# A change to a kernel

A Trainium2 kernel in Tile. Each change is traced through the code before it is run; then its result is given, and at the end why.

## The inputs

From the reference program:

~~~python
D_MODEL = 2048
BATCH = 1
SEQ = 512
DEPTH = 1
DEC_BATCH = 8
DEC_SEQ = 1
PAST_LEN = 4096
PAGE_SIZE = 128
MIX_WIDTH = D_MODEL
DN_WIDTH = MIX_WIDTH // 2
DN_HEADS = 8
DN_HEAD_DIM = DN_WIDTH // DN_HEADS
CONV_W = 4
CHUNK = 64
POOL_WIDTH = MIX_WIDTH - DN_WIDTH
POOL_WINDOWS = (2, 4, 8, 16)
N_POOL_GROUPS = len(POOL_WINDOWS)
POOL_GROUP = POOL_WIDTH // N_POOL_GROUPS
POOL_BUF = max(POOL_WINDOWS) - 1
D_FF = -(-8 * D_MODEL // (3 * 256)) * 256
IN_COLS = 4 * DN_WIDTH + 2 * DN_HEADS + POOL_WIDTH
EPS = 1e-6
kernel_name = "hymba_gdn_pool_decoder_step"
_drawn_inputs = setup_inputs
def setup_inputs(seed: int = 0) -> dict:
    key = jax.random.key(seed)
    ks = jax.random.split(key, 20)
    f32 = jnp.float32
    def nrm(k, shape, scale):
        return jax.random.normal(k, shape, f32) * scale
    x_prompt = nrm(ks[0], (BATCH, SEQ, D_MODEL), 1.0)
    x_sample = nrm(ks[1], (DEC_BATCH, DEC_SEQ, D_MODEL), 1.0)
    state_delta = nrm(ks[2], (DEPTH, DEC_BATCH, DN_HEADS, DN_HEAD_DIM, DN_HEAD_DIM), DN_HEAD_DIM ** -0.5)
    state_conv = nrm(ks[3], (DEPTH, DEC_BATCH, CONV_W - 1, 3 * DN_WIDTH), 1.0)
    state_pool = nrm(ks[4], (DEPTH, DEC_BATCH, POOL_BUF, POOL_WIDTH), 1.0)
    norm_mix = 1.0 + nrm(ks[5], (DEPTH, D_MODEL), 0.02)
    w_in = nrm(ks[6], (DEPTH, D_MODEL, IN_COLS), D_MODEL ** -0.5)
    conv_w = nrm(ks[7], (DEPTH, CONV_W, 3 * DN_WIDTH), CONV_W ** -0.5)
    a_log = jnp.log(jax.random.uniform(ks[8], (DEPTH, DN_HEADS), f32, 1.0, 16.0))
    dt = jnp.exp(jax.random.uniform(ks[9], (DEPTH, DN_HEADS), f32, math.log(1e-3), math.log(1e-1)))
    dt_bias = dt + jnp.log(-jnp.expm1(-dt))
    dn_norm = 1.0 + nrm(ks[10], (DEPTH, DN_HEAD_DIM), 0.02)
    w_pool = nrm(ks[11], (DEPTH, N_POOL_GROUPS, POOL_GROUP, POOL_GROUP), POOL_GROUP ** -0.5)
    pool_scale = 1.0 + nrm(ks[12], (DEPTH, POOL_WIDTH), 0.1)
    w_out = nrm(ks[13], (DEPTH, MIX_WIDTH, D_MODEL), (2 * DEPTH * MIX_WIDTH) ** -0.5)
    norm_ffn = 1.0 + nrm(ks[14], (DEPTH, D_MODEL), 0.02)
    w_gate_up = nrm(ks[15], (DEPTH, D_MODEL, 2 * D_FF), D_MODEL ** -0.5)
    w_down = nrm(ks[16], (DEPTH, D_FF, D_MODEL), (2 * DEPTH * D_FF) ** -0.5)
    norm_final = 1.0 + nrm(ks[17], (D_MODEL,), 0.02)
    return {"x_prompt": x_prompt, "x_sample": x_sample,
            "state_delta": state_delta, "state_conv": state_conv, "state_pool": state_pool,
            "norm_mix": norm_mix, "w_in": w_in, "conv_w": conv_w, "a_log": a_log,
            "dt_bias": dt_bias, "dn_norm": dn_norm, "w_pool": w_pool, "pool_scale": pool_scale,
            "w_out": w_out, "norm_ffn": norm_ffn, "w_gate_up": w_gate_up, "w_down": w_down,
            "norm_final": norm_final}
def setup_inputs(seed=0):
    import zlib
    import numpy as np
    out = dict(_drawn_inputs(seed))
    spreads = {}
    factors = {'dn_norm': 8.0, 'norm_ffn': 5.457, 'norm_final': 2.816}
    for name, (base, spread) in spreads.items():
        noise = np.random.default_rng([zlib.crc32(name.encode()), seed]).standard_normal(out[name].shape)
        drawn = base * np.exp(spread * noise) if base else spread * noise
        out[name] = __import__('jax').numpy.asarray(drawn.astype(out[name].dtype))
    for name, factor in factors.items():
        out[name] = (out[name] * factor).astype(out[name].dtype)
    return out
~~~

## The kernel

This version passes the check below. Parts that the changes do not touch are left out, as marked.

~~~python
from contextlib import ExitStack
import concourse.bass as bass
import concourse.tile as tile
from concourse import mybir
from concourse._compat import with_exitstack
from concourse.masks import make_identity
F32 = mybir.dt.float32
F32R = mybir.dt.float32r
I32 = mybir.dt.int32
AF = mybir.ActivationFunctionType
ALU = mybir.AluOpType
AX = mybir.AxisListType
PSUM = bass.MemoryType.PSUM
DRAM = bass.MemoryType.DRAM
P = 128
D = 2048
KT = D // P
NB = 8
SEQ = 512
NTOK = NB + SEQ
H = 8
NCH = 4
FF = 5632
FT = FF // P
# ... lines 25 to 27 left out
HALF = NTOK // 2
FP = FT // 2
SIZES = (7, 7, 8)
HG = 8
# ... lines 32 to 37 left out
class Weave:
    def __init__(self):
        self.tracks, self.wait, self.now = ([], [], [], []), [0] * 4, 0
    def add(self, task, track=0, delay=0):
        self.tracks[track].append((task, self.now + delay))
    def step(self):
# ... lines 44 to 56 left out
def decoder_kernel(ctx, tc, x_prompt, x_sample, state_delta, state_conv, state_pool, norm_mix, w_in,
# ... lines 58 to 61 left out
    te, act, dve, pool, sp = nc.tensor, nc.scalar, nc.vector, nc.gpsimd, nc.sync
    const = ctx.enter_context(tc.tile_pool(name="const", bufs=1))
    dram = ctx.enter_context(tc.tile_pool(name="dram", bufs=1, space=DRAM))
    ps_mm = ctx.enter_context(tc.tile_pool(name="ps_mm", bufs=3, space=PSUM))
    ps_dn = ctx.enter_context(tc.tile_pool(name="ps_dn", bufs=5, space=PSUM))
    wpl = ctx.enter_context(tc.tile_pool(name="wpl", bufs=3))
    xs_ = ExitStack()
    xpl = xs_.enter_context(tc.tile_pool(name="xpl", bufs=1))
    mpl = ctx.enter_context(tc.tile_pool(name="mpl", bufs=1, side="right"))
# ... lines 71 to 92 left out
    mixa = mpl.tile([P, 8, NTOK], F32, name="mixa")
    mixb = mpl.tile([P, 8, NTOK], F32, name="mixb")
    mix = [mixa[:, k, :] for k in range(8)] + [mixb[:, k, :] for k in range(8)]
# ... lines 96 to 99 left out
    a_d = dram.tile([FP, P, 8, HALF], F32, name="a_d")
    weave = Weave()
    def granule(view, k0, n, mcols, parts=None):
        raw = wpl.tile([P, HG * P], F32, tag="raw", name="raw")
        hi = wpl.tile([P, HG * P], F32R, tag="hi", name="hi")
        lo = wpl.tile([P, HG * P], F32R, tag="lo", name="lo")
        f = n * mcols
        def load(ks=slice(0, n)):
            sp.dma_start(raw[:, :f].rearrange("p (k c) -> p k c", k=n)[:, ks, :], view[:, k0 + ks.start:k0 + ks.stop, :])
        def cut(eng, r=slice(0, f)):
            if eng is act:
                act.copy(hi[:, r], raw[:, r])
            else:
                dve.tensor_tensor(lo[:, r], raw[:, r], hi[:, r].bitcast(F32), op=ALU.subtract)
# ... lines 114 to 122 left out
    def weights(view, K, parts=None):
# ... lines 124 to 127 left out
        for n in sizes:
            hi, lo = granule(view, k0, n, P, parts)
# ... lines 130 to 135 left out
    def step(acc, w, hi, lo, ci, k):
# ... lines 137 to 141 left out
    def product(w, hi, lo, evict, skew=SKEW):
# ... lines 143 to 160 left out
        dve.tensor_tensor(lo, src, hi.bitcast(F32), op=ALU.subtract)
    def part(hk, half, k0=0, k1=8):
        return (mixa, mixb)[hk][:, k0:k1, HALF * half:HALF * half + HALF]
    def subtract(dst, a, b):
# ... lines 165 to 214 left out
    with tc.tile_pool(name="ph0", bufs=2) as ph0, tc.high_priority(offset=10 * AHEAD), tc.manual_schedule():
# ... lines 216 to 225 left out
        def square_sums(ti, eng, cols=slice(0, D), j=0):
            src, out = xts[ti][:, cols], ss0[:, 2 * ti + j:2 * ti + j + 1]
# ... lines 228 to 247 left out
        class Block:
# ... lines 249 to 254 left out
            def turn(self, ts=(0, 1)):
                if 0 in ts:
                    self.pt = pst()
                for kk in range(2):
                    for t in ts:
                        c = 256 * kk + P * t
                        te.transpose(self.pt[:, c:c + P],
                                     xts[1 + 2 * self.ci + t][:, (self.k + kk) * P:(self.k + kk + 1) * P], ident)
            def fetch(self, eng):
                pt = self.pt.rearrange("p (k c) -> p k c", k=2)
                if eng is act:
                    act.copy(self.raw, pt)
                else:
                    dve.tensor_copy(self.raw, pt)
            def high(self):
                for kk in range(2):
                    act.activation(self.hi[:, kk, :], self.raw[:, kk, :], AF.Copy, scale=nmix(self.k + kk))
            def low(self):
                for kk in range(2):
                    dve.scalar_tensor_tensor(self.lo[:, kk, :], self.raw[:, kk, :], nmix(self.k + kk),
                                             self.hi[:, kk, :].bitcast(F32), op0=ALU.mult, op1=ALU.subtract)
# ... lines 276 to 280 left out
        raw3 = wpl.tile([P, HG * P], F32, tag="raw", name="raw")
        hi3, lo3 = (ph0.tile([P, HG * P], F32R, name=f"{x}3", bufs=1) for x in ("hi", "lo"))
# ... lines 283 to 310 left out
        def first(ci, j):
# ... lines 312 to 431 left out
    with ExitStack() as p1:
# ... lines 433 to 435 left out
        def d1tile(tag, shape, name, dtype=F32):
            return (pre if tag == "ext" else d1).tile(shape, dtype, tag=tag, name=name, bufs=BUFS[tag])
        def scratch(*tags):
            width = {"nb": 1024, "u": 1024}
# ... lines 440 to 634 left out
        def query_rows(h, qT):
# ... lines 636 to 639 left out
            rows = d.rearrange("(i p) (j f) -> j p i f", p=32, j=4)
# ... lines 641 to 643 left out
        def output_columns(h, on):
# ... lines 645 to 649 left out
            rows = d.rearrange("c (i p) (j q) -> j p (c i) q", p=32, q=32)
# ... lines 651 to 719 left out
        def delta(h, qT, vT):
# ... lines 721 to 760 left out
            S = None
            for c in range(NCH):
# ... lines 763 to 779 left out
                S2 = d1tile("S", [P, P], "S")
# ... lines 781 to 786 left out
                S = S2
# ... lines 788 to 813 left out
        def sample_norms():
# ... lines 815 to 842 left out
            for ut in utfs:
                uf = ut.rearrange("p a c j -> p (a c j)")
                pool.memset(uf, 0.0)
                for half in range(2):
                    j, z = len(smp["cols"]), uf[:, 512 * half:512 * half + 512]
                    src = kqf[:, j:2 * H * 4:4, :]
# ... lines 849 to 902 left out
        def conv_out():
            for half in range(2):
                pt = pst()
                te.transpose(pt[:96, 0:P], ccs[:, 4 * half:4 * half + 4, :].rearrange("p b t -> p (b t)"), ident)
                st = d1tile("st", [P, P], "st")
# ... lines 908 to 914 left out
            st = d1tile("st", [P, P], "st")
# ... lines 916 to 924 left out
        def pool_tile(t, operands):
# ... lines 926 to 930 left out
            def evict(ci, c0, c1, acc):
# ... lines 932 to 934 left out
                else:
                    normed_out(pe0[:, 15 + 256:15 + 512], acc, 264, NTOK, 264)
# ... lines 937 to 940 left out
            while d < win:
                lo = 15 - (win - 2 * d)
                nxt = d1tile("g3", [P, 528], "pes")
                dve.tensor_tensor(nxt[:, lo:527], cur[:, lo:527], cur[:, lo - d:527 - d], op=ALU.add)
# ... lines 945 to 947 left out
            pw = d1tile("s2", [P, NTOK], "pw")
            dve.scalar_tensor_tensor(pw[:, NB:NTOK], cur[:, 15:527], 1.0 / win, pe0[:, 15:527],
                                     op0=ALU.mult, op1=ALU.subtract)
            dve.tensor_tensor(pw[:, 0:NB], spv[:, :, t], pcs[:, :, t], op=ALU.add)
            dve.scalar_tensor_tensor(pw[:, 0:NB], pw[:, 0:NB], 1.0 / win, pcs[:, :, t],
                                     op0=ALU.mult, op1=ALU.subtract)
            hi, lo = operands(t)
            split(hi, lo, pw)
        def pool_mix(gi, dh, dl):
            hi, lo = granule(wpv[:, gi], 0, 2, 256)
            yield 1
            for mo in range(2):
                w = [(hi[:, k, mo * P:(mo + 1) * P], lo[:, k, mo * P:(mo + 1) * P]) for k in range(2)]
                m = 8 + 2 * gi + mo
                for ci, (c0, c1) in enumerate(CHUNKS):
                    acc = {ci: pst()[:, :c1 - c0]}
                    for k in range(2):
                        step(acc, w, dh, dl, ci, k)
                    with tc.high_priority(offset=AHEAD):
                        act.activation(mix[m][:, c0:c1], acc[ci], AF.Copy, scale=pscale(m - 8))
                    yield 1
        def pool_out():
            pt = pst()
            te.transpose(pt[:64, 0:P], pcs.rearrange("p b t -> p (b t)"), ident)
            st = d1tile("st", [P, P], "st")
            dve.tensor_copy(st[:64, :], pt[:64, 0:P])
            for b in range(NB):
                act.dma_start(np_sample[0, b, 14, :].rearrange("(t p) -> t p", p=P), st[8 * b:8 * b + 8, :])
            yield 1
            pt = pst()
            te.transpose(pt[:120, 0:P], pcp.rearrange("p j t -> p (j t)"), ident)
            st = d1tile("st", [P, P], "st")
            dve.tensor_copy(st[:120, :], pt[:120, 0:P])
            sp.dma_start(np_prompt[0, 0].rearrange("j (t p) -> (j t) p", p=P), st[:120, :])
        def qv_tiles(h):
            utf = utfs[h % 2].rearrange("p a c j -> p (a c) j")
            for q in range(4):
                r = slice(32 * q, 32 * q + 32)
                sp.dma_start(utf[r, :, r], ud_d[h, q].rearrange("a c s j -> s (a c) j"))
# ... lines 987 to 993 left out
        for b in range(2):
            for h in range(4 * b, 4 * b + 4):
                qkv_tile(1, h, mixb[:, h % 4, 0:SEQ],
                         {0: ext_first, 1: ext_second}.get(h))
# ... lines 998 to 1012 left out
        def operands(t):
            gi = t // 2
            if gi not in splits:
                tags = ("ext", "ext") if gi == 3 else (("aq", "vs"), ("qts", "xt_"))[gi % 2]
                dh = [d1tile(x, [P, NTOK], "dh", F32R) for x in tags]
                dl = [d1tile("kd", [P, NTOK], "dl", F32R) for _ in range(2)]
# ... lines 1019 to 1025 left out
        order = [*range(8), 14, 15, 12, 13, 10, 11, 8, 9]
        subtract(part(0, 1), part(0, 1), part(0, 0))
        for k in order[:14]:
            split(xhk[k], xlk[k], mix[k])
        w = weights(w_out[0].rearrange("(k p) c -> p k c", p=P)[:, :, 8 * P:9 * P], KT)
        acc_out = [ps_mm.tile([P, HALF], F32, tag="mm", name="mm") for _ in range(3)]
        def step_out(i, half):
            k = order[i]
            (wh, wl), c = w[k], slice(HALF * half, HALF * half + HALF)
# ... lines 1035 to 1039 left out
        for i in range(KT + SKEW):
            if i == 14:
                weave.finish(1)
                for k in order[14:]:
                    split(xhk[k], xlk[k], mix[k])
# ... lines 1045 to 1048 left out
            weave.step()
        mixed_t3 = mixed(2, 8), mixed(0, 2)
    pres.close()
    c1s.close()
    def stacked(name, bufs=1, side="left"):
        stack = ExitStack()
        return stack, stack.enter_context(tc.tile_pool(name=name, bufs=bufs, side=side, reuse_waits="tile"))
    f12s, f12 = stacked("f12", side="right")
    def form_tiles(pool_, name):
        return tuple(pool_.tile([P, 8, HALF], F32R, name=name + x) for x in "hl")
    b11, b21 = form_tiles(f12, "b11"), form_tiles(f12, "b21")
    t4s, t4p = stacked("t4p", side="right")
    sc0s, sc0 = stacked("sc0", side="right")
    p2as, p2a = stacked("p2a", side="right")
    sqa = p2a.tile([P, NTOK], F32, name="sqa")
    rb2 = p2a.tile([P, NTOK], F32, name="rb2")
    p2s, p2 = stacked("p2", side="right")
    cm = p2.tile([P, 3, HALF], F32, name="cmo")
    wov = w_out[0].rearrange("(k p) c -> p k c", p=P)
    forms = {"B11": (xh[:, 0:8, 0:HALF], xl[:, 0:8, 0:HALF]), "B21": (xh[:, 8:16, 0:HALF], xl[:, 8:16, 0:HALF]),
             "B22": (xh[:, 8:16, HALF:], xl[:, 8:16, HALF:]), "T1": (xh[:, 0:8, HALF:], xl[:, 0:8, HALF:]),
             "T2": b11, "T3": b21, "T4": form_tiles(t4p, "t4o")}
    wgv = w_gate_up[0].rearrange("(k p) c -> p k c", p=P)
    FORM = {"M1": ("A11", "B11"), "M2": ("A12", "B21"), "M3": ("S4", "B22"), "M4": ("A22", "T4"),
# ... lines 1073 to 1082 stand in the diff
        t = t[:, :src.shape[1] * P]
        sp.dma_start(t.rearrange("p (k c) -> p k c", c=P), src)
        return t
    def cut_raw(raw, pool_=wpl):
        n = raw.shape[1]
        hi = pool_.tile([P, HG * P], F32R, tag="hi", name="hi")[:, :n]
        lo = pool_.tile([P, HG * P], F32R, tag="lo", name="lo")[:, :n]
        act.copy(hi, raw)
        dve.tensor_tensor(lo, raw, hi.bitcast(F32), op=ALU.subtract)
        return [x.rearrange("p (k c) -> p k c", c=P) for x in (hi, lo)]
    def passes(acc, w, form, start=True, stop=True, ks=None):
        (wh, wl), (xf, xg) = w, forms[form]
        for k in ks or range(wh.shape[1]):
            te.matmul(acc, wh[:, k, :], xf[:, k, :], start=start and k == 0, stop=False)
            te.matmul(acc, wh[:, k, :], xg[:, k, :], start=False, stop=False)
            te.matmul(acc, wl[:, k, :], xf[:, k, :], start=False, stop=stop and k == wh.shape[1] - 1)
# ... lines 1099 to 1108 stand in the diff
                             "S1": ("S2", "A11", "A11", ALU.add), "S4": ("A12", "S2", "A12", ALU.subtract)}[name]
            r[name] = r[dst]
            dve.tensor_tensor(r[name], r[a], r[b], op=op)
        def multiply(self, n):
            self.bank[n] = self.take()
            w, form = FORM[n]
            k0 = 0
            for k, task in self.between.get(n, ()):
                if k > k0:
                    passes(self.bank[n], self.w[w], form, stop=False, ks=range(k0, k))
                task()
                k0 = k
            passes(self.bank[n], self.w[w], form, ks=range(k0, self.w[w][0].shape[1]))
        def take(self):
            return pst()[:, :HALF]
        def combine(self, n):
            m1, u2, u3 = (cm[:, q, :] for q in range(3))
            b = self.bank
            if n == "M1":
                act.copy(m1, b[n])
            elif n == "M6":
                dve.tensor_tensor(u2, m1, b[n], op=ALU.add)
                dve.tensor_tensor(u3, u2, b["M7"], op=ALU.add)
                self.out(1, 0, u3, b["M4"])
            elif n == "M5":
                self.out(1, 1, u3, b[n])
                dve.tensor_tensor(u2, u2, b[n], op=ALU.add)
            elif n == "M2":
                self.out(0, 0, m1, b[n])
            elif n == "M3":
                self.out(0, 1, u2, b[n])
        def plain(self, hook):
            w = self.w
            a, (b0, *c) = [pst()[:, :HALF] for _ in range(2)], [pst()[:, :HALF] for _ in range(3)]
            passes(a[0], w["A11"], "B11")
            passes(a[1], w["A21"], "B11")
            hook(0)
            for i in range(2):
                act.copy(cm[:, i, :], a[i])
            passes(b0, w["A12"], "B21")
            passes(c[0], w["A11"], "T1", stop=False)
            self.cut("A22")
            hook(1)
            self.out(0, 0, cm[:, 0, :], b0)
            passes(c[1], w["A21"], "T1", stop=False)
            hook(2)
            passes(c[0], w["A12"], "B22", start=False)
            b1 = pst()[:, :HALF]
            passes(b1, w["A22"], "B21")
            hook(3)
            self.out(0, 1, cm[:, 0, :], c[0])
            self.out(1, 0, cm[:, 1, :], b1)
            passes(c[1], w["A22"], "B22", start=False)
            hook(4)
            self.out(1, 1, cm[:, 1, :], c[1])
    class LastPair(Pair):
        def __init__(self, view, to, done):
            super().__init__(view, None)
            self.to, self.done = to, done
        def take(self):
            return ps_mm.tile([P, HALF], F32, tag="mm", name="mm")
        def add(self, name):
            r = self.raw
            a, b, dst, op = {"S3": ("A11", "A21", "A21", ALU.subtract), "S2": ("A22", "S3", "S3", ALU.subtract),
                             "S1": ("S2", "A11", "A11", ALU.add), "S4": ("A12", "S2", "S2", ALU.subtract)}[name]
            r[name] = r[dst]
            dve.tensor_tensor(r[name], r[a], r[b], op=op)
        def combine(self, n):
            m1, u2, u3 = (cm[:, q, :] for q in range(3))
            p = self.bank[n]
            def add(x, a, b=None):
                dve.tensor_tensor(x, a, x if b is None else b, op=ALU.add)
            if n == "M1":
                act.copy(m1, p)
                add(self.to(0, 0), m1)
            elif n == "M7":
                add(u3, p, m1)
            elif n == "M6":
                add(u3, p)
                add(u2, p, m1)
                add(self.to(1, 1), u3)
                add(self.to(1, 0), u3)
            elif n == "M5":
                add(self.to(1, 1), p)
                self.done(1, 1)
                add(u2, p)
                add(self.to(0, 1), u2)
                self.done(None, 1)
            elif n == "M3":
                add(self.to(0, 1), p)
                self.done(0, 1)
            elif n == "M2":
                add(self.to(0, 0), p)
                self.done(0, 0)
            elif n == "M4":
# ... lines 1204 to 1210 stand in the diff
            j = i % 7
            hook(q, j)
            if q + 1 < len(pairs):
                swap = q + 2 == len(pairs) and order is FIRST
                name = {0: "A21", 2: "A11", 3: "A12" if swap else "A22", 4: "A22" if swap else "A12"}.get(j)
# ... lines 1216 to 1222 stand in the diff
            if name and (name != "S4" or lastly):
                p.cut(name, pool_)
            if name4 == "S4" or name4[:1] == "S" and lastly:
                p4.add(name4)
            pairs[q].multiply(n)
            pairs[q].combine(n)
            if name == "S4" and not lastly:
                p.cut(name, pool_)
    def gate_out(i, half, a, b):
        c = slice(HALF * half, HALF * half + HALF)
        dve.tensor_tensor(sg[:, i, c], a, b, op=ALU.add)
        act.activation(sg[:, i, c], sg[:, i, c], AF.Silu)
    def up_out(i, half, a, b):
        dve.tensor_tensor(quarters[:, 4 + 2 * i + half, :], a, b, op=ALU.add)
    def ffn_pair(fp, up):
        return Pair(lambda i, j: wgv[:, 8 * j:8 * j + 8, up * FF + (2 * fp + i) * P:up * FF + (2 * fp + i + 1) * P],
                    up_out if up else gate_out)
    gu = [ffn_pair(fp, up) for fp in range(FP) for up in range(2)]
    def gated(fp):
        dve.tensor_tensor(quarters[:, 0:4, :], quarters[:, 4:8, :],
                          sg.rearrange("p i (h c) -> p (i h) c", h=2), op=ALU.mult)
    def to_dram(fp):
        q = quarters
        pool.tensor_tensor(q[:, 4:8:2, :], q[:, 1:4:2, :], q[:, 0:2, :], op=ALU.subtract)
        pool.tensor_tensor(q[:, 5, :], q[:, 3, :], q[:, 4, :], op=ALU.subtract)
        pool.tensor_tensor(q[:, 7, :], q[:, 2, :], q[:, 5, :], op=ALU.subtract)
        pool.dma_start(a_d[fp], q)
    def sample_state(i):
        h, hf = divmod(i, 2)
        bs = slice(4 * hf, 4 * hf + 4)
# ... lines 1253 to 1258 left out
        yield
# ... lines 1260 to 1265 left out
        yield
    ctx.enter_context(tc.manual_schedule())
    def roots(half):
        pn = pst()
        for j, t0 in enumerate((0, P, HALF - P)):
# ... lines 1271 to 1278 left out
    def diagonals(rv):
        dg = p2a.tile([P, HALF], F32, tag="dg", name="dg", bufs=1)
        for j, (t0, n) in enumerate(((0, P), (P, P), (2 * P, HALF - 2 * P))):
            dve.tensor_scalar(dg[:, t0:t0 + n], ident[:, P - n:P], rv[:, j:j + 1], None, op0=ALU.mult)
        return dg
    def spread(half, dg):
        pb = pst()[:, :HALF]
        te.matmul(pb, ones, dg, start=True, stop=True)
        act.copy(rb2[:, HALF * half:HALF * half + HALF], pb)
# ... lines 1288 to 1294 left out
    def mix_t1(k0, k1, eng=dve):
        x = part(0, 0, k0, k1)
        eng.tensor_tensor(x, part(0, 1, k0, k1), x, op=ALU.subtract)
    def cut_form(name, src, k0=0, k1=8):
        hi, lo = forms[name]
        cuts = [slice(k, k + 2) for k in range(k0, k1, 2)]
        for r in cuts:
            act.copy(hi[:, r, :], src[:, r, :])
        for r in cuts:
            dve.tensor_tensor(lo[:, r, :], src[:, r, :], hi[:, r, :].bitcast(F32), op=ALU.subtract)
    clock, ready, weigh = [0], [], []
    def out_pair(m0):
        def out(i, half, a, b):
            x = mix[m0 + i][:, HALF * half:HALF * half + HALF]
            dve.tensor_tensor(x, x, a, op=ALU.add)
            dve.tensor_tensor(x, x, b, op=ALU.add)
            if half:
                ready.append((m0 + i, clock[0]))
        return Pair(lambda i, j: wov[:, 8 * j:8 * j + 8, (m0 + i) * P:(m0 + i + 1) * P], out)
    def squares_out(now=False):
        while ready and (now or ready[0][1] + 1 < clock[0]):
            m, _ = ready.pop(0)
            sq = p2.tile([P, NTOK], F32, tag="sq", name="sq")
            act.activation(sq, mix[m], AF.Square)
            pool.dma_start(h_d[m], mix[m])
            (dve if now else pool).tensor_tensor(sqa, sqa, sq, op=ALU.add)
            weigh.append((m, clock[0] + 3))
        while weigh and (now or weigh[0][1] <= clock[0]):
            m, _ = weigh.pop(0)
            act.activation(mix[m], mix[m], AF.Copy, scale=nffn(m))
    PAIRS = (10, 12, 0, 2, 4, 6)
    ops = [out_pair(m) for m in PAIRS]
    last = out_pair(KT - 2)
    r21o = fb[:, 6 * NTOK:6 * NTOK + HG * P]
    xr = p2.tile([P, NTOK], F32, name="xr")
    sp.dma_start(xr, xs_d[8])
    raw9 = [load_raw(wov[:, 8 * k:8 * k + 8, 9 * P:10 * P]) for k in range(2)]
    ops[0].load("A11")
    w9 = [cut_raw(raw9[0]), cut_raw(raw9[1], sc0)]
    ops[0].load("A22")
    ops[0].load("A12")
    for k0 in (0, 6):
        for x in ("T2", "T4"):
            cut_form(x, part(1, int(x == "T2")), k0, k0 + 2)
    for make in mixed_t3:
        make()
    ops[0].load("A21", r21o)
    pool.dma_start(mix[9], xs_d[9])
    acc9 = [pst()[:, :HALF] for _ in range(3)]
    def add9(*parts):
        for x, c in parts:
            dve.tensor_tensor(mix[9][:, halves[c]], mix[9][:, halves[c]], acc9[x], op=ALU.add)
    passes(acc9[0], w9[0], "B11")
    ops[0].cut("A11")
    for x in ("T2", "T4"):
        cut_form(x, part(1, int(x == "T2")), 2, 6)
    for m in (10, 11):
        pool.dma_start(mix[m], xs_d[m])
    ops[0].cut("A22")
    ops[0].add("S3")
    halves = slice(0, HALF), slice(HALF, NTOK)
    for c in halves:
        dve.tensor_tensor(xr[:, c], xr[:, c], acc_out[0], op=ALU.add)
    for half, c in enumerate(halves):
        dve.tensor_tensor(mix[8][:, c], xr[:, c], acc_out[1 + half], op=ALU.add)
# ... lines 1360 to 1391 left out
    def place(pair, name, hold):
        hi, lo = (hold.rearrange("p k c -> p (k c)")[:, j * HG * P:(j + 1) * HG * P] for j in range(2))
        raw = pair.raw[name]
        act.copy(hi, raw)
        dve.tensor_tensor(lo, raw, hi.bitcast(F32), op=ALU.subtract)
        pair.w[name] = [x.rearrange("p (k c) -> p k c", c=P) for x in (hi, lo)]
    def high(name, src, k):
        act.copy(forms[name][0][:, k:k + 2, :], src[:, k:k + 2, :])
    def low(name, src, k):
        hi, lo = forms[name]
        dve.tensor_tensor(lo[:, k:k + 2, :], src[:, k:k + 2, :], hi[:, k:k + 2, :].bitcast(F32), op=ALU.subtract)
    def stream(name, src, make, lag=1):
# ... lines 1404 to 1409 left out
    def minus(dst, a, b):
        def make(k):
            r = slice(k, k + 2)
            dve.tensor_tensor(dst[:, r, :], a[:, r, :], b[:, r, :], op=ALU.subtract)
        return make
    def add_to(i, half, acc):
        x = mix[KT - 2 + i][:, HALF * half:HALF * half + HALF]
        dve.tensor_tensor(x, x, acc, op=ALU.add)
    def finish(i, half, acc):
        c = slice(HALF * half, HALF * half + HALF)
        add_to(i, half, acc)
        sq = p2.tile([P, NTOK], F32, tag="sq", name="sq")[:, c]
        act.activation(sq, mix[KT - 2 + i][:, c], AF.Square)
        act.dma_start(h_d[KT - 2 + i][:, c], mix[KT - 2 + i][:, c])
# ... lines 1424 to 1426 left out
    last.cut("A12")
    gu[0].load("A21")
    passes(acc_a[0], w["A11"], "B11")
    last.cut("A22", sc0)
    gu[1].load("A11")
    passes(acc_a[1], w["A21"], "B11")
# ... lines 1433 to 1436 left out
    place(gu[0], "A11", forms["T4"][0])
    gu[1].load("A21")
    passes(acc_b[0], w["A12"], "B21")
    total(*finish(0, 0, acc_b[0]))
    place(gu[0], "A21", forms["T4"][1])
    gu[0].load("A12")
    passes(acc_b[1], w["A22"], "B21")
    total(*finish(1, 0, acc_b[1]))
    weighted(0)
    passes(acc_c[0], w["A11"], "T1", stop=False, ks=range(6))
    rv = roots(0)
    passes(acc_c[0], w["A11"], "T1", stop=False, ks=range(6, 8))
    passes(acc_c[1], w["A21"], "T1", stop=False, ks=range(5))
    spread(0, diagonals(rv))
    gu[1].cut("A11")
    gu[0].load("A22")
    passes(acc_c[1], w["A21"], "T1", stop=False, ks=range(5, 8))
    passes(acc_c[0], w["A12"], "B22", start=False)
    forms["B11"], held = b11, forms["T4"]
    stream("B11", part(0, 0), lambda k: normed(0, 0, k, k + 2))
    total(*finish(0, 1, acc_c[0]))
    passes(acc_c[1], w["A22"], "B22", start=False)
    total(*finish(1, 1, acc_c[1]))
    xs_.close()
    p2s.close()
    cms, cmp_ = stacked("cmp")
    cm = cmp_.tile([P, 3, HALF], F32, name="cm")
    sg = cmp_.tile([P, 2, NTOK], F32, name="sg")
    fls = {}
    for x in ("B22", "T1", "T2", "T3"):
        fls[x], fl = stacked("fl" + x)
        forms[x] = form_tiles(fl, x)
    forms["B21"] = b21
# ... lines 1470 to 1473 left out
    halves = slice(0, HALF), slice(HALF, NTOK)
    w0, w1 = gu[0].w, gu[1].w
    passes(a0[0], w0["A11"], "B11")
    passes(a0[1], w0["A21"], "B11", ks=range(2))
    rv = roots(1)
    gu[1].cut("A21")
    gu[1].load("A12")
# ... lines 1481 to 1485 left out
    passes(a0[1], w0["A21"], "B11", ks=range(2, 8))
    a1 = two()
    passes(a1[0], w1["A11"], "B11", ks=range(2))
    spread(1, dg)
    for k in range(0, 8, 2):
        high("B21", part(1, 0), k)
        low("B21", part(1, 0), k)
    gu[0].cut("A12")
    gu[1].load("A22")
    passes(a1[0], w1["A11"], "B11", ks=range(2, 8))
    for j in range(2):
        for c in halves:
            act.copy(sg[:, j, c], a0[j])
    gu[0].cut("A22", sc0)
    gu[2].load("A11")
    passes(a1[1], w1["A21"], "B11")
# ... lines 1502 to 1504 left out
    stream("T1", part(0, 0), t1)
    for j in range(2):
        act.copy(cm[:, j, :], a1[j])
    h0 = two()
    passes(h0[0], w0["A12"], "B21")
    passes(h0[1], w0["A22"], "B21")
    stream("B22", part(1, 1), lambda k: normed(1, 1, k, k + 2))
    for j in range(2):
        gate_out(j, 0, sg[:, j, halves[0]], h0[j])
    c1 = [ps_mm.tile([P, HALF], F32, tag="mm", name="mm"), pst()[:, :HALF]]
    for k in range(0, 8, 2):
        for acc, wk in zip(c0 + c1, (w0["A11"], w0["A21"], w1["A11"], w1["A21"])):
            passes(acc, wk, "T1", stop=False, ks=range(k, k + 2))
    stream("T3", part(0, 1), minus(part(0, 1), part(1, 1), part(0, 1)))
    gu[1].cut("A12")
    gu[2].load("A22")
    place(gu[1], "A22", held[0])
    passes(c0[0], w0["A12"], "B22", start=False)
    passes(c0[1], w0["A22"], "B22", start=False)
    stream("T2", part(1, 1), minus(part(1, 1), part(1, 1), part(0, 0)))
    gu[2].load("A21", mixa[:, 4:6, :].rearrange("p k c -> p (k c)")[:, 0:HG * P])
    gu[2].cut("A11")
    for j in range(2):
        gate_out(j, 1, sg[:, j, halves[1]], c0[j])
    h1 = two()
    passes(h1[0], w1["A12"], "B21")
    passes(c1[0], w1["A12"], "B22", start=False)
    passes(h1[1], w1["A22"], "B21")
    passes(c1[1], w1["A22"], "B22", start=False)
    p2as.close()
    sc0s.close()
    t4s.close()
    fls["T4"], fl = stacked("flT4")
    t4h = fl.tile([P, 8, HALF], F32R, name="T4h")
    flls, fll = stacked("fll", side="right")
    forms["T4"] = (t4h, fll.tile([P, 8, HALF], F32R, name="T4l"))
    stream("T4", part(1, 0), minus(part(1, 0), part(1, 0), part(1, 1)))
    gu[2].add("S3")
    up_out(0, 0, cm[:, 0, :], h1[0])
    gu[2].cut("A22")
    gu[2].load("A12")
    up_out(0, 1, cm[:, 0, :], c1[0])
    gu[2].cut("S3")
    gu[2].add("S2")
    up_out(1, 0, cm[:, 1, :], h1[1])
# ... lines 1550 to 1584 stand in the diff
            if not first:
                adding.append((sq[:, c0:c1], sq2[:, c0:c1]))
    late = {}
    def add_up(eng=dve, n=9):
        while adding and n:
            n -= 1
            sq, total = adding.pop(0)
            eng.tensor_tensor(total, total, sq, op=ALU.add)
    def down_pair(part_, mp):
        q0, q1 = sum(SIZES[:part_]), sum(SIZES[:part_ + 1])
        def view(i, j):
            return wdq[:, q0:q1, j, (2 * mp + i) * P:(2 * mp + i + 1) * P]
        def to(i, half):
            return mix[2 * mp + i][:, HALF * half:HALF * half + HALF]
        def out(i, half, a, b):
            x = to(i, half)
            dve.tensor_tensor(x, x, a, op=ALU.add)
            dve.tensor_tensor(x, x, b, op=ALU.add)
            if half and part_ == len(SIZES) - 1:
                ready.append((2 * mp + i, 0, NTOK, clock[0]))
        def done(i, half):
            if i is None:
                add_up(n=1)
                return
            m, c = 2 * mp + i, slice(HALF * half, HALF * half + HALF)
            last = half in late
            sq = sql[:, c] if last else wdp.tile([P, HALF], F32, tag="sqh", name="sqh")
            act.activation(sq, mix[m][:, c], AF.Square)
            act.activation(mix[m][:, c], mix[m][:, c], AF.Copy, scale=nfin(m))
            if last:
                if half:
                    add_up()
                dve.tensor_tensor(sq2[:, c], sq2[:, c], late[half], op=ALU.add)
            else:
                late[half] = sq
        if part_ == len(SIZES) - 1 and mp == ORDER[-1]:
            return LastPair(view, to, done)
# ... lines 1622 to 1671 stand in the diff
    def token_sums(tiles):
        pn = pst()
        for j, t in enumerate(tiles):
            c = tile_(t)
            te.matmul(pn[:, 2 * j:2 * j + 2], sq2[:, c], ones[:, 0:2], start=True, stop=False)
            te.matmul(pn[:, 2 * j:2 * j + 2], sql[:, c], ones[:, 0:2], start=False, stop=True)
        return pn
    def roots_of(pn, tiles):
        n = len(tiles)
        sv = wdp.tile([P, 2], F32, tag="sv", name="sv", bufs=3)
        rs = wdp.tile([P, 2], F32, tag="rv", name="rv", bufs=3)
        dve.tensor_scalar(sv[:, :n], pn[:, 0:2 * n].rearrange("p (j o) -> p j o", o=2)[:, :, 0], 1.0 / D, EPS,
                          op0=ALU.mult, op1=ALU.add)
        pow_mhalf(rs[:, :n], sv[:, :n])
        for j, t in enumerate(tiles):
            rv[t] = rs[:, j:j + 1]
    def token_roots(tiles):
        roots_of(token_sums(tiles), tiles)
    def sample_squares():
        s8 = wdp.tile([P, NB], F32, name="s8")
        pool.tensor_tensor(s8, sq2[:, 0:NB], sql[:, 0:NB], op=ALU.add)
        ss = wdp.tile([P, P], F32, name="sqs")
# ... lines 1694 to 1697 left out
    def turn_tokens(t, kgs, bank=None):
        for kg in kgs:
            pt = turned_[t, kg] = (bank or pst)()
            for kk in range(4):
                te.transpose(pt[:, kk * P:(kk + 1) * P], mix[4 * kg + kk][:, tile_(t)], ident)
    outs = {}
    def out_groups(t, kgs):
        for kg in kgs:
            if (t, kg // 2) not in outs:
                outs[t, kg // 2] = (fins[0][1] if fins else wpl).tile(
                    [P, HG * P], F32, tag="ot" if fins else "raw", name="ot")
# ... lines 1709 to 1712 left out
            o = ot[:, 512 * (kg % 2):512 * (kg % 2) + 512]
            if kg % 2 == 0:
                act.activation(o, pt, AF.Copy, scale=rv[t])
            else:
                dve.tensor_scalar(o, pt, rv[t], None, op0=ALU.mult)
            if not todo:
                sp.dma_start(y_prompt[0][P * t:P * t + P, 1024 * (kg // 2):1024 * (kg // 2) + 1024], ot)
    def wide_bank():
        return ps_mm.tile([P, 512], F32, tag="mm", name="mm")
    def sample_rows():
        xs = fins[0][1].tile([P, P], F32, name="xs", bufs=1)
        for m in range(2):
            pool.tensor_copy(xs.rearrange("p (b k) -> p k b", b=NB)[:, 8 * m:8 * m + 8, :], (mixa, mixb)[m][:, :, 0:NB])
        return xs
    def sample_out_rows(pt):
# ... lines 1728 to 1760 stand in the diff
    turn_tokens(3, (2, 3, 1))
    pn = token_sums((0, 1))
    ss = sample_squares()
    out_groups(3, (2, 3))
    roots_of(pn, (0, 1))
    turn_tokens(3, (0,))
    out_groups(3, (1, 0))
    turn_tokens(0, (2, 3, 1), wide_bank)
    xs = sample_rows()
    out_groups(0, (2, 3))
    turn_tokens(0, (0,))
    out_groups(0, (1, 0))
    turn_tokens(1, (2,))
    pt = pst()
    te.matmul(pt[:, P:P + 2], ss, ones[:, 0:2], start=True, stop=True)
# ... lines 1776 to 1783 left out
    fins[0][0].close()
    for x in ("T1", "B22"):
        fls[x].close()
    cms.close()
    for x in (wds, flls, f12s):
        x.close()
# ... lines 1790 to 1795 left out
def kernel(**inputs):
# ... lines 1797 to 1803 left out
    for name in _INS:
        a = _np.ascontiguousarray(inputs[name])
        arrays[f"in_{name}_dram"] = a
        args.append(nc.dram_tensor(f"in_{name}_dram", a.shape, _mybir.dt.from_np(a.dtype), kind="ExternalInput").ap())
    for i, (shape, dtype) in enumerate(_OUTS):
        dt = _mybir.dt.from_np(_np.dtype(dtype))
        args.append(nc.dram_tensor(f"out_{i}_dram", shape, dt, kind="ExternalOutput").ap())
# ... lines 1811 to 1814 left out
~~~

## The check

Each version is built for the chip and then run in the instruction-level simulator with its race detector on. The run must end, and the outputs must be finite and agree with the reference within bounds. A version can fail by a data race, a semaphore race, a deadlock, NaN or inf, wrong values, a read of memory that it has not written, or a refusal by the build. The simulator fills memory that was never written with NaN and refuses most reads of bytes that still belong to an earlier tile. Tile gives a tile its slot at its first write; tiles of one tag take their slots in the order in which the code first writes them, while other ready work may be reordered; a deadlock over slots is found when the kernel is built. The race detector takes semaphore waits and drains, with what follows from them, as order. Queue order serves between TensorE's matmuls and transposes, except in the row-tile case below; on another engine it does not order a compute instruction's write after an earlier compute instruction's read, whatever the distance. It also counts as data races, when nothing orders them, two engines on one PSUM bank and 32-partition quadrant, reads included; two matmuls from different row tiles of one tiling mode into one bank and quadrant; and two Pool instructions in which different Q7 cores both read or both write the same 16 partitions, the cores being counted from each operand's start partition. A wait on an engine's compute instruction covers its earlier compute instructions. Most reads of SBUF or PSUM bytes last written under another tensor's name are refused, padding included.

## Change 1, to the kernel above

~~~diff
--- before.py
+++ after.py
@@ -1073,10 +1073,11 @@
             "M5": ("S1", "T1"), "M6": ("S2", "T2"), "M7": ("S3", "T3")}
     FIRST = ("M1", "M2", "M4", "M7", "M6", "M5", "M3")
     LASTLY = ("M1", "M7", "M6", "M5", "M3", "M2", "M4")
+    CROSSED = ("M4", "M7", "M1", "M6", "M5", "M2", "M3")
     STEADY = ("M1", "M4", "M7", "M6", "M5", "M2", "M3")
     fb = mixb.rearrange("p k c -> p (k c)")
     quarters = mixa[:, 0:4, :].rearrange("p k c -> p (k c)").rearrange("p (q c) -> p q c", q=8)
-    rows = [mix[m] for m in (4, 5, 10, 11, 12, 13, 14, 15)]
+    sums_d = dram.tile([len(SIZES), 4, 2, P, HG * P], F32, name="sums_d")
     def load_raw(src, t=None):
         if t is None:
             t = wpl.tile([P, HG * P], F32, tag="raw", name="raw")
@@ -1099,10 +1100,17 @@
     class Pair:
         def __init__(self, view, out):
             self.view, self.out, self.raw, self.w, self.bank, self.between = view, out, {}, {}, {}, {}
+            self.sums = None
         def load(self, name, t=None):
             self.raw[name] = load_raw(self.view(int(name[1]) - 1, int(name[2]) - 1), t)
         def cut(self, name, pool_=wpl):
             self.w[name] = cut_raw(self.raw[name], pool_)
+        def recall(self, name, pool_):
+            src, n = self.sums[int(name[1]) - 1], self.width
+            w = [pool_.tile([P, HG * P], F32R, tag=x, name=x)[:, :n] for x in ("hi", "lo")]
+            for j, t in enumerate(w):
+                sp.dma_start(t.bitcast(F32), src[j, :, :n])
+            self.w[name] = [t.rearrange("p (k c) -> p k c", c=P) for t in w]
         def add(self, name):
             r = self.raw
             a, b, dst, op = {"S3": ("A11", "A21", "A21", ALU.subtract), "S2": ("A22", "S3", "A22", ALU.subtract),
@@ -1204,7 +1212,9 @@
                 add(self.to(1, 0), p)
                 self.done(1, 0)
     def strassen(pairs, r21, hook, extra, order=FIRST):
-        steps = [(q, n) for q in range(len(pairs)) for n in (order if q == len(pairs) - 1 else STEADY)]
+        phase = 0 if pairs[0].sums is None else 1
+        steps = [(q, n) for q in range(len(pairs)) for n in (
+            CROSSED if pairs[q].sums is not None else order if q == len(pairs) - 1 else STEADY)]
         def block(i):
             return (pairs[steps[i][0]], FORM[steps[i][1]][0]) if i < len(steps) else (None, "")
         for i, (q, n) in enumerate(steps):
@@ -1216,7 +1226,11 @@
                 if name:
                     pairs[q + 1].load(name, r21 if name == "A21" else None)
             (p, name), (p4, name4) = block(i + 3), block(i + 4)
-            pool_ = extra if i % 4 == 0 else wpl
+            pool_ = extra if i % 4 == phase else wpl
+            if p4 and p4.sums is not None and name4[0] == "S":
+                name4 = ""
+            if p and p.sums is not None and name[0] == "S":
+                name = ""
             lastly = isinstance(p4 or p, LastPair)
             if name4 in ("S1", "S2", "S3") and not lastly:
                 p4.add(name4)
@@ -1550,35 +1564,25 @@
     up_out(1, 1, cm[:, 1, :], c1[1])
     QUARTER = ("B11", "B12", "B21", "B22", "T1", "T2", "T3", "T4")
     wdq = w_down[0].rearrange("(q j p) c -> p q j c", j=2, p=P)
-    stage, spare, staged = [], [], {}
     def fetch(name, part_):
-        n = SIZES[part_]
-        staged[name] = []
+        n, fp = SIZES[part_], sum(SIZES[:part_])
         for r in range(0, n, 2):
             k = min(2, n - r)
-            if part_ == 0:
-                st = rows[len(spare) % len(rows)]
-                spare.append(name)
-            else:
-                st = stage[-1][1].tile([P, NTOK], F32, tag="st", name="st", bufs=7)
-            st = st.rearrange("p (k c) -> p k c", k=2)[:, 0:k, :]
-            fp = sum(SIZES[:part_]) + r
-            pool.dma_start(st, a_d[fp:fp + k, :, QUARTER.index(name), :].rearrange("k p c -> p k c"))
-            staged[name].append((r, st))
+            pool.dma_start(forms[name][1][:, r:r + k, :].bitcast(F32),
+                           a_d[fp + r:fp + r + k, :, QUARTER.index(name), :].rearrange("k p c -> p k c"))
     def fill(name, part_):
-        if name not in staged:
-            fetch(name, part_)
         hi, lo = forms[name]
-        for r, st in staged.pop(name):
-            k = st.shape[1]
-            act.copy(hi[:, r:r + k, :], st)
-            dve.tensor_tensor(lo[:, r:r + k, :], st, hi[:, r:r + k, :].bitcast(F32), op=ALU.subtract)
+        for r in range(0, SIZES[part_], 2):
+            x = slice(r, min(r + 2, SIZES[part_]))
+            raw = lo[:, x, :].bitcast(F32)
+            act.copy(hi[:, x, :], raw)
+            dve.tensor_tensor(lo[:, x, :], raw, hi[:, x, :].bitcast(F32), op=ALU.subtract)
     adding = []
     def squares(now=False):
         if ready and (now or ready[0][3] < clock[0]):
             m, c0, c1, _ = ready.pop(0)
             x = mix[m][:, c0:c1]
-            first = m == 2 * ORDER[0]
+            first = m == 2 * ORDER[0] + 1
             sq = sq2 if first else wdp.tile([P, NTOK], F32, tag="sq", name="sq")
             act.activation(sq[:, c0:c1], x, AF.Square)
             act.activation(x, x, AF.Copy, scale=nfin(m))
@@ -1622,50 +1626,99 @@
         return Pair(view, out)
     ORDER = (3, 2, 5, 6, 7, 4, 0, 1)
     dps = [[down_pair(part_, mp) for mp in ORDER] for part_ in range(len(SIZES))]
+    for part_, n in enumerate(SIZES):
+        dps[part_][0].sums, dps[part_][0].width = sums_d[part_], n * P
     r21s = fb[:, 0:HG * P], sg.rearrange("p i c -> p (i c)")[:, 0:HG * P]
     TAIL = {0: ("+A21",), 2: ("+A11",), 3: ("+A12",), 4: ("+A22",), 5: ("A11",), 6: ("A21",)}
-    LAST = {0: ("+A11", "+A21", "+A12", "T3"), 1: ("+A22", "B11"), 2: ("A11",), 3: ("T1", "A21"), 4: ("A12", "B21", "<B22")}
-    HEAD = {0: ("B22", "+A11", "+A22", "+A21"), 1: ("+A12",), 2: ("A11", "S3", "T2"), 3: ("A22",), 4: ("-S3", "S2")}
-    def turn(events, p, r21, part_=0):
+    LAST = {0: ("<B11", "T3"), 1: ("+A12", "?S1"), 2: ("<T1", "A22", "T2"), 3: ("<B21", "A11", "B11"), 4: ("<B22", "T1")}
+    CROSS = {2: ("?S4", "B21"), 3: ("B22",)}
+    def turn(events, p, part_=0):
         for x in events:
             if x[0] == "+":
-                p.load(x[1:], r21 if x == "+A21" else None)
-            elif x[0] in "A-":
-                p.cut(x.strip("-"))
-            elif x[0] == "S":
-                p.add(x)
+                p.load(x[1:])
+            elif x[0] == "?":
+                p.recall(x[1:], {"S1": xcp, "S2": sfp[1][1]}.get(x[1:], sfp[0][1]))
             elif x[0] == "<":
                 fetch(x[1:], part_)
+            elif x[0] == "A":
+                p.cut(x)
             else:
                 fill(x, part_)
-    def run(pairs, r21, hook=None, order=FIRST, last=None):
-        if stage:
-            stage.pop()[0].close()
+    def run(pairs, r21, hook=None, order=FIRST, last=None, part_=None):
         def during(q, j):
             if hook:
                 hook(q, j)
+            if part_ is not None and q == 0:
+                turn(CROSS.get(j, ()), pairs[0], part_)
             if last and q == len(pairs) - 1:
-                turn(TAIL.get(j, ()), last, r21)
-        xcs, xcp = stacked("xc")
+                for x in TAIL.get(j, ()):
+                    if x[0] == "+":
+                        last.load(x[1:], r21 if x == "+A21" else None)
+                    else:
+                        last.cut(x)
         strassen(pairs, r21, during, xcp, order)
-        xcs.close()
-        stage.append(stacked("st"))
-    def cross(part_, last, done=None, then=None):
-        r21, r21_ = r21s if part_ == 0 else r21s[1:] * 2
+    def cross(part_, last):
+        first = dps[part_][0]
+        for x in ("T4", "T3", "T2"):
+            fetch(x, part_)
         last.cut("A12")
-        fill("T4", part_)
-        last.plain(lambda step: turn(LAST[step], dps[part_][0], r21, part_))
-        if done:
-            done()
-        dps[part_][0].plain(lambda step: turn(HEAD[step], dps[part_][1], r21_, part_))
-        if then:
-            then()
+        turn(("+A22", "?S3", "+A11", "?S2", "T4"), first, part_)
+        last.plain(lambda step: turn(LAST[step], first, part_))
+    spare = [fb[:, 2 * NTOK + i * HG * P:2 * NTOK + (i + 1) * HG * P] for i in range(3)]
+    spare.append(mixa[:, 4:6, :].rearrange("p k c -> p (k c)")[:, 0:HG * P])
+    def sums_ahead(part_):
+        p, n = dps[part_][0], SIZES[part_] * P
+        r = [x[:, :n] for x in spare]
+        def load(i, name):
+            sp.dma_start(r[i].rearrange("p (k c) -> p k c", c=P), p.view(int(name[1]) - 1, int(name[2]) - 1))
+        def join(i, a, b, op):
+            dve.tensor_tensor(r[i], r[a], r[b], op=op)
+        def high(i, a):
+            act.copy(r[i].bitcast(F32R), r[a])
+        def low(i, a):
+            dve.tensor_tensor(r[a].bitcast(F32R), r[a], r[i], op=ALU.subtract)
+        def store(name, i, a):
+            for j, x in enumerate((i, a)):
+                sp.dma_start(p.sums[int(name[1]) - 1, j, :, :n], r[x])
+        for i, name in enumerate(("A11", "A21", "A22")):
+            load(i, name)
+        yield
+        join(1, 0, 1, ALU.subtract)
+        yield
+        high(3, 1)
+        join(2, 2, 1, ALU.subtract)
+        yield
+        low(3, 1)
+        yield
+        store("S3", 3, 1)
+        join(0, 2, 0, ALU.add)
+        yield
+        load(1, "A12")
+        high(3, 0)
+        yield
+        low(3, 0)
+        yield
+        store("S1", 3, 0)
+        join(1, 1, 2, ALU.subtract)
+        yield
+        high(3, 2)
+        high(0, 1)
+        yield
+        low(3, 2)
+        yield
+        store("S2", 3, 2)
+        low(0, 1)
+        yield
+        store("S4", 0, 1)
+        yield
     def hidden(q, j):
         if j == 1 and q % 2 == 0:
             gated(q // 2)
             to_dram(q // 2)
         if q % 2 == 1 and j in (0, 3) and q < 32:
             next(states[q // 2])
+        if j == (1 if q % 2 else 4):
+            next(ahead, None)
     rv, fins, smps = {}, [], {}
     def tile_(t):
         return slice(NB + P * t, NB + P * t + P)
@@ -1728,33 +1781,42 @@
         o = fins[0][1].tile([P, P], F32, name="os", bufs=1)
         dve.tensor_scalar(o, pt[:, 0:P], rv["s"], None, op0=ALU.mult)
         act.dma_start(y_sample.rearrange("b s (k p) -> (b s k) p", p=P), o)
+    wds = wdp = sq2 = sql = None
     def sums(q, j):
-        if q < len(dps[-1]) - 2 or j < 2:
-            add_up(pool if q < 4 else dve)
+        nonlocal wds, wdp, sq2, sql
+        if (q, j) == (0, 5):
+            sfp[1][0].close()
+            wds, wdp = stacked("wd", side="right")
+            sq2 = wdp.tile([P, NTOK], F32, name="sq2")
+            sql = wdp.tile([P, NTOK], F32, name="sql")
+        if q < len(dps[-1]) - 1 or j < 2:
+            add_up(pool if q < 5 else dve)
         squares()
         clock[0] += 1
     sss, ssp = stacked("ss", 2, "right")
+    xcs, xcp = stacked("xc")
     states = [sample_state(i) for i in range(16)]
+    ahead = (x for part_ in range(len(SIZES)) for x in sums_ahead(part_))
     run(gu[2:-1], r21s[0], hidden, STEADY, gu[-1])
     sss.close()
+    sfp = [stacked("sf"), stacked("sg")]
     for m in (6, 7):
         pool.dma_start(mix[m], h_d[m])
-    cross(0, gu[-1], lambda: gated(FP - 1), lambda: to_dram(FP - 1))
+    cross(0, gu[-1])
+    gated(FP - 1)
+    to_dram(FP - 1)
     for mp in ORDER[1:]:
         for m in (2 * mp, 2 * mp + 1):
             pool.dma_start(mix[m], h_d[m])
     for part_ in range(1, len(SIZES)):
-        run(dps[part_ - 1][1:-1], r21s[1], None, STEADY, dps[part_ - 1][-1])
+        run(dps[part_ - 1][:-1], r21s[1], None, STEADY, dps[part_ - 1][-1], part_ - 1)
         cross(part_, dps[part_ - 1][-1])
-    stage.pop()[0].close()
-    wds, wdp = stacked("wd", side="right")
-    sq2 = wdp.tile([P, NTOK], F32, name="sq2")
-    sql = wdp.tile([P, NTOK], F32, name="sql")
     lastp = dps[-1][-1]
     lastp.between["M2"] = [(4, lambda: turn_tokens(2, (2, 3, 1)))]
     lastp.between["M4"] = [(1, lambda: token_roots((2, 3))), (5, lambda: turn_tokens(2, (0,))), (6, lambda: out_groups(2, (2, 3, 1, 0)))]
-    run(dps[-1][1:], r21s[1], sums, LASTLY)
-    stage.pop()[0].close()
+    run(dps[-1], r21s[1], sums, LASTLY, part_=len(SIZES) - 1)
+    sfp[0][0].close()
+    xcs.close()
     for x in ("T4", "T3", "T2"):
         fls[x].close()
     fins.append(stacked("fin", 6))
~~~

### Trace

1. The hunks in order.
 - Constants: `CROSSED` added, `rows` removed, DRAM tile `sums_d` [3,4,2,128,1024] added.
 - `Pair`: `sums`, and `recall`, which DMAs hi/lo into tags `hi`/`lo` of a given pool.
 - `strassen`: `CROSSED` for a pair with sums, `phase`, and skips for S blocks.
 - `fetch`/`fill`: raw quarters land in `forms[name][1]`; the `st` tiles are gone. `first` becomes row 2*ORDER[0]+1.
 - Tables `LAST`, `CROSS`; `turn`, `run`, `cross`; new generator `sums_ahead` using `spare` slices of mixb and mixa; `hidden` advances it.
 - Tail: `sums` opens `wd` late; pools `xc`, `sf`, `sg` live long; the first pair of each part joins `run`.

2. `sums_ahead` algebra, part 0 (n = 896). r0=A11, r1=A21, r2=A22. `join(1, 0, 1, ALU.subtract)` gives S3=A11-A21. `join(2, 2, 1, ...)` gives S2=A22-S3 before `low(3, 1)` overwrites r1. `join(0, 2, 0, ALU.add)` gives S1. A12 enters r1 after S3's store has read it in program order; r1-r2 gives S4. Hi/lo pairs stored are (3,1), (3,0), (3,2), (0,1). These match `Pair.add`, so the sums are right.

3. Does the generator finish, and is its storage free? It yields 12 times per part, 36 in all. `hidden` advances once per q (j=4 for even q, j=1 for odd). `gu` has 44 pairs and `gu[2:-1]` has 41, so the last store is issued by q=35. Spare columns are 1040 to 4111 of mixb (rows 10 to 15) and mixa rows 4, 5. `r21s[0]` is columns 0 to 1023, and `quarters` is mixa rows 0 to 3. mixa rows 4, 5 held `gu[2]`'s A21, turned into S3, cut and used in S2 before the run; the first write there is at the third advance. Rows 10 to 15 are reloaded from `h_d` only after `cross(0, ...)`. No live data is overwritten.

4. Does `fetch` overwrite a form still in use? T4, T3, T2 are fetched at the start of `cross`; `plain` uses only B11, B21, T1, B22. `LAST[0]` fetches B11 after both B11 products; `<T1` comes at hook 2, after `passes(c[1], w["A21"], "T1", ...)`; `<B21` at hook 3 follows `passes(b1, w["A22"], "B21")`; `<B22` at hook 4 follows the last B22 product. Tile turns these program-order reads into waits.

5. Are forms filled before use? `CROSSED` order is M4/T4, M7/T3, M1/B11, M6/T2, M5/T1, M2/B21, M3/B22. Fills: T4 in `cross`, T3 step 0, T2 step 2, B11 step 3, T1 step 4, B21 at j=2, B22 at j=3, with uses at j=5 and 6. `fill` copies raw to hi, then writes lo over raw elementwise: same address in and out, dtype of the last write F32R. For part size 7 the last slice is 6:7 in both functions, and `passes` runs over 7 blocks only.

6. Combining under `CROSSED`: M6 needs m1 and banks M4, M7; all precede it. Four banks (M4, M7, M1, M6) are live, of five in `ps_dn`. M5 then completes row 1, so row 7 is ready before row 6. `first = m == 2 * ORDER[0] + 1` is 7, which agrees. M5 is at j=4; its ready entry has the clock value after that hook, so `squares` takes it at j=6. `sq2` is made at j=5. No None is dereferenced.

7. Slot deadlock? Raw slots (3): last's A11, A12, A22. `+A22` reuses A11's (cut in TAIL), `+A11` reuses A12's (cut first in `cross`), `+A12` at hook 1 reuses A22's, cut just before the hook. wpl hi slots: last's A11, A21, A12; A22 takes A11's after its T1 product; first's A22 takes A21's at hook 2; first's A11 takes A12's at hook 3. Each release precedes its demand.

8. Extra pool with `phase` 1. Cuts at i%4==1 serve blocks divisible by 4. Block 4 is S1, recalled into `xcp`; block 8 is cut at i=5, after S1's use at i=4. Middle: i=8 has blocks 9, 10, 11 in wpl and 8 in extra. End of a 49-step run: block 48 is in extra, cut at i=45; TAIL cuts at i=47 and 48 find wpl slots of 45 and 46 free. The final run has 56 steps; block 52 takes extra at i=49, after 48. S3 and S4 share `sf`: S4 is recalled at j=2, S3 used at j=1. This counts out.

9. Skips in `strassen`: i=0 would cut S2 and add S1, i=1 cut S1, i=2 add S4, i=3 cut S4; all are blanked for the pair with sums. A12 is cut at i=2 normally. At i=5 `add("S3")` for pair 1 finds A21 (j=0) and A11 (j=2) loaded. The thresholds in `sums` shift by one with one more pair: 7 instead of 6, consistent.

10. Pool nesting: left stack has ..., T4, xc, sf, sg. `sg` closes at (0,5), S2's last use being at j=3; then sf, xc, T4, T3, T2. Right: sss closed before, wd opened over flls, closed first. LIFO holds on both sides.

11. Space, the `const` pool apart: wpl 36864, mix tiles 33280, seven forms 116480, cm and sg 7280: 193904 bytes. With xc, sf, sg (24576): 218480. The former cross had 208464 with `st` (14560). The Trainium skill puts usable SBUF at about 208 KiB (212992) once the descriptor scratch is taken, 224 KiB (229376) without it. Whether the scratch is at its default lies in left-out lines, as does the size of `sss`, which stood beside `xc` in the passing version. Full closure is impossible: an open risk of refusal. Closing `sg` before opening `wd` keeps the later peak near 218160, no higher.

12. Operand legality. `recall` writes F32R tiles through `bitcast(F32)` from F32 DRAM on SP: no cast, which matters since the Trainium skill ties DMA casts to GpSimd. The stored bits were rounded by F32R writes in `high`/`low`. Whether the builder insists that the matmul operand's own writer be F32R is not visible. Partitions all start at 0, and no DMA touches PSUM.

13. Weighing. Algebra, ordering, slots and pool nesting close. The riskiest new access is the matmul read of recalled S tiles; `sp.dma_start(t.bitcast(F32), src[j, :, :n])`, after `store` in the same DRAM tile, supplies the bytes. Against a pass stand the space total of step 11 and the writer dtype of step 12, both build refusals that the printed lines do not establish. The forecast is a pass, with refusal as the main alternative.

Verdict before the run: it passes the check (chance of passing: 62 in 100).

### Result

The version passed the check. It also gave the right result on a Trainium2 chip.

## Why change 1 passed

A near version read memory that it had not written, or went out of bounds:

~~~text
RuntimeError: Attempt to read data for sbuf tensor sq2_23719 (id: 2011) accessed memory that's potentially conflicting with
  - hi_23285 (line 1110, id: 1991)
~~~

From that version to this one:

~~~diff
--- before.py
+++ after.py
@@ -1583,5 +1583,5 @@
             m, c0, c1, _ = ready.pop(0)
             x = mix[m][:, c0:c1]
-            first = m == 2 * ORDER[0]
+            first = m == 2 * ORDER[0] + 1
             sq = sq2 if first else wdp.tile([P, NTOK], F32, tag="sq", name="sq")
             act.activation(sq[:, c0:c1], x, AF.Square)
~~~

The riskiest place is the start of the running sum `sq2`. The code's rule is that the row `squares` pops first must write `sq2` itself, because every other row that it pops enters `adding`, and `add_up` then reads `sq2`.

The first pair of each part now runs in `CROSSED` order. M5 at j=4 calls `self.out(1, 1, u3, b[n])`, which makes row 2*3+1 = 7 ready. M3 at j=6 makes row 6 ready. In the last part, M5's entry carries the clock value that the j=4 hook left, so `ready[0][3] < clock[0]` first holds at j=6 and row 7 is popped. `first = m == 2 * ORDER[0] + 1` then sends its square into `sq2`.

The near version tests for row 6. There row 7 goes to an ordinary `sq` and is queued against `sq2`. The next hook, q=1 and j=0, calls `add_up`, while row 6 is popped only at j=1. So `sq2` is read unwritten.

The message names that read of `sq2` and the older tile `hi`, which matches the tile made in `recall`. It is likely the S2 copy in the pool that `sfp[1][0].close()` frees just before `sq2` is made. The old test fitted the earlier code, where `plain` finished this pair and called `self.out(0, 1, ...)` before `self.out(1, 1, ...)`.

The trace in hindsight. Step 6 decided it: it found "row 7 is ready before row 6", and recounting confirms M5 at j=4, M3 at j=6 and the pop at j=6. The recounts hold: 12 yields per part, 41 pairs, and 193904 + 24576 = 218480 bytes.

Step 13 put the main risk on the recalled S tiles, whereas the near version's run puts it on `sq2`. Step 11 rested on left-out lines, and step 12 on a build rule that was not visible. The result settles both for this kernel: it builds although the printed sum exceeds the skill page's rough 212992 usable bytes, so that figure did not bind this build, and the tiles that `recall` writes by SP through `bitcast(F32)` from the DRAM tile `sums_d` are accepted as matmul operands.

To carry over. When a change alters the order in which rows finish, check that the row chosen to initialise a running sum is still the first one popped, before any queued addition reads that sum.
